# Order of the start-up DMA loads and placement of the second weight split in the first normalisation loop

A Trainium2 kernel in raw Bass, reviewed for correctness before it was run.

## The reference

~~~python
import jax, jax.numpy as jnp
from jax import lax
import numpy as np
D_MODEL = 1024
BATCH = 1
SEQ = 512
DEPTH = 2
N_META = 16
EPS = 1e-6
D_FF = 4 * D_MODEL
A_HEADS = 4
A_DQK = D_MODEL // 8
A_DV = D_MODEL // 4
A_CHUNK = 64
B_WIDTH = D_MODEL
B_BLOCKS = 8
B_BLOCK = B_WIDTH // B_BLOCKS
CONV_W = 4
LRU_C = 8.0
C_HEADS = 8
C_Q_LORA = 3 * D_MODEL // 8
C_KV_LORA = D_MODEL // 4
C_NOPE = 64
C_ROPE = 32
C_V = 64
ROPE_THETA = 10000.0
D_HEADS = 8
D_HD = 64
ATT_BLOCK = 128
N_EVEN = (DEPTH + 1) // 2
N_ODD = DEPTH // 2
EVEN_SIZES = (A_HEADS * A_DQK, A_HEADS * A_DQK, A_HEADS * A_DV, A_HEADS * A_DV, A_HEADS, A_HEADS, B_WIDTH, B_WIDTH)
ODD_SIZES = (C_Q_LORA, C_KV_LORA, C_ROPE, D_HEADS * D_HD, D_HEADS * D_HD, D_HEADS * D_HD, D_HEADS)
P_EVEN = sum(EVEN_SIZES)
P_ODD = sum(ODD_SIZES)
kernel_name = "hybrid_mlstm_rglru_mla_fox_trunk"
def rmsnorm(x, g):
    xf = x.astype(jnp.float32)
    y = xf * lax.rsqrt(jnp.mean(xf * xf, axis=-1, keepdims=True) + EPS) * g.astype(jnp.float32)
    return y.astype(x.dtype)
def split_cols(z, sizes):
    out, start = [], 0
    for s in sizes:
        out.append(z[..., start:start + s])
        start += s
    return out
def pad_time(a, n, value=0.0):
    widths = [(0, 0), (0, 0), (n, 0)] + [(0, 0)] * (a.ndim - 3)
    return jnp.pad(a, widths, constant_values=value)
def to_heads(a, n_heads, d):
    b, t, _ = a.shape
    return a.reshape(b, t, n_heads, d).transpose(0, 2, 1, 3)
def from_heads(a):
    b, h, t, d = a.shape
    return a.transpose(0, 2, 1, 3).reshape(b, t, h * d)
def rope(x, pos):
    half = x.shape[-1] // 2
    freqs = ROPE_THETA ** (-jnp.arange(half, dtype=jnp.float32) / half)
    ang = pos[:, None, :, None].astype(jnp.float32) * freqs
    cos, sin = jnp.cos(ang), jnp.sin(ang)
    xf = x.astype(jnp.float32)
    x1, x2 = xf[..., :half], xf[..., half:]
    return jnp.concatenate([x1 * cos - x2 * sin, x1 * sin + x2 * cos], axis=-1).astype(x.dtype)
def mlstm_chunkwise(q, k, v, logi, logf):
    bn, nh, tp, dqk = q.shape
    dv = v.shape[-1]
    nc = tp // A_CHUNK
    def chunks(a):
        a = a.astype(jnp.float32).reshape(bn, nh, nc, A_CHUNK, *a.shape[3:])
        return jnp.moveaxis(a, 2, 0)
    causal = jnp.tril(jnp.ones((A_CHUNK, A_CHUNK), dtype=bool))
    def step(carry, inp):
        c_state, n_state, m_state = carry
        qj, kj, vj, ij, fj = inp
        b = jnp.cumsum(fj, axis=-1)
        dmat = jnp.where(causal, b[..., :, None] - b[..., None, :] + ij[..., None, :], -jnp.inf)
        inter = b + m_state[..., None]
        m_row = jnp.maximum(inter, jnp.max(dmat, axis=-1))
        w_intra = jnp.exp(dmat - m_row[..., None])
        w_inter = jnp.exp(inter - m_row)
        s = jnp.einsum('bhtd,bhsd->bhts', qj, kj) * w_intra
        num = (w_inter[..., None] * jnp.einsum('bhtd,bhde->bhte', qj, c_state)
               + jnp.einsum('bhts,bhse->bhte', s, vj))
        den = w_inter * jnp.einsum('bhtd,bhd->bht', qj, n_state) + jnp.sum(s, axis=-1)
        h = num / jnp.maximum(jnp.abs(den), jnp.exp(-m_row))[..., None]
        g = b[..., -1]
        dk = g[..., None] - b + ij
        m_new = jnp.maximum(g + m_state, jnp.max(dk, axis=-1))
        wk = jnp.exp(dk - m_new[..., None])
        sc = jnp.exp(g + m_state - m_new)
        c_new = sc[..., None, None] * c_state + jnp.einsum('bhs,bhsd,bhse->bhde', wk, kj, vj)
        n_new = sc[..., None] * n_state + jnp.einsum('bhs,bhsd->bhd', wk, kj)
        return (c_new, n_new, m_new), h
    init = (jnp.zeros((bn, nh, dqk, dv), jnp.float32),
            jnp.zeros((bn, nh, dqk), jnp.float32),
            jnp.zeros((bn, nh), jnp.float32))
    _, hs = lax.scan(step, init, (chunks(q), chunks(k), chunks(v), chunks(logi), chunks(logf)))
    return jnp.moveaxis(hs, 0, 2).reshape(bn, nh, tp, dv)
def causal_depthwise_conv(x, w, b):
    k, c = w.shape
    y = lax.conv_general_dilated(x, w[:, None, :], window_strides=(1,), padding=[(k - 1, 0)],
                                 dimension_numbers=('NWC', 'WIO', 'NWC'), feature_group_count=c)
    return y + b
def rglru(x, w_a, b_a, w_x, b_x, lam):
    bn, t, w = x.shape
    xb = x.reshape(bn, t, B_BLOCKS, B_BLOCK)
    r = jax.nn.sigmoid(jnp.einsum('btgi,gij->btgj', xb, w_a).reshape(bn, t, w) + b_a)
    i = jax.nn.sigmoid(jnp.einsum('btgi,gij->btgj', xb, w_x).reshape(bn, t, w) + b_x)
    log_a = -LRU_C * r.astype(jnp.float32) * jax.nn.softplus(-lam.astype(jnp.float32))
    a = jnp.exp(log_a)
    u = jnp.sqrt(-jnp.expm1(2.0 * log_a)) * (i * x).astype(jnp.float32)
    def combine(left, right):
        a1, u1 = left
        a2, u2 = right
        return a1 * a2, a2 * u1 + u2
    _, h = lax.associative_scan(combine, (a, u), axis=1)
    return h.astype(x.dtype)
def blocked_causal_attention(q, k, v, scale, n_pad, fcum=None):
    bn, nh, tp, _ = q.shape
    nb = tp // ATT_BLOCK
    kpos = jnp.arange(tp)
    kvalid = kpos >= n_pad
    def one_block(i):
        start = i * ATT_BLOCK
        qb = lax.dynamic_slice_in_dim(q, start, ATT_BLOCK, axis=2)
        qpos = start + jnp.arange(ATT_BLOCK)
        logits = jnp.einsum('bhqd,bhkd->bhqk', qb, k, preferred_element_type=jnp.float32) * scale
        if fcum is not None:
            fq = lax.dynamic_slice_in_dim(fcum, start, ATT_BLOCK, axis=2)
            logits = logits + (fq[..., :, None] - fcum[..., None, :])
        mask = (kpos[None, :] <= qpos[:, None]) & (kvalid[None, :] | (kpos[None, :] == qpos[:, None]))
        p = jax.nn.softmax(jnp.where(mask, logits, -jnp.inf), axis=-1)
        return jnp.einsum('bhqk,bhkd->bhqd', p.astype(v.dtype), v)
    out = lax.map(one_block, jnp.arange(nb))
    return jnp.moveaxis(out, 0, 2).reshape(bn, nh, tp, v.shape[-1])
def even_mixer(h, ln, w_in, b_if, a_norm_g, conv_w, conv_b, w_ra, b_ra, w_rx, b_rx, lam, w_out):
    bn, t, _ = h.shape
    z = rmsnorm(h, ln) @ w_in
    q, k, v, o, ig, fg, xb, gb = split_cols(z, EVEN_SIZES)
    q = to_heads(q, A_HEADS, A_DQK)
    k = to_heads(k, A_HEADS, A_DQK) * (A_DQK ** -0.5)
    v = to_heads(v, A_HEADS, A_DV)
    gates = (jnp.concatenate([ig, fg], axis=-1) + b_if).astype(jnp.float32)
    logi = gates[..., :A_HEADS].transpose(0, 2, 1)
    logf = jax.nn.log_sigmoid(gates[..., A_HEADS:]).transpose(0, 2, 1)
    pad = A_CHUNK - N_META
    ha = mlstm_chunkwise(pad_time(q, pad), pad_time(k, pad), pad_time(v, pad),
                         pad_time(logi, pad, -jnp.inf), pad_time(logf, pad))[:, :, pad:]
    ha = rmsnorm(ha.astype(h.dtype), a_norm_g) * jax.nn.sigmoid(to_heads(o, A_HEADS, A_DV))
    xc = causal_depthwise_conv(xb, conv_w, conv_b)
    hb = rglru(xc, w_ra, b_ra, w_rx, b_rx, lam) * jax.nn.gelu(gb)
    return jnp.concatenate([from_heads(ha), hb], axis=-1) @ w_out
def odd_mixer(h, pos_full, ln, w_in, b_f, g_qa, g_kva, w_uq, w_ukv, g_qn, g_qr, g_kn, g_kr,
              g_fq, g_fk, w_out):
    bn, t, _ = h.shape
    z = rmsnorm(h, ln) @ w_in
    cq, ckv, kr, fq, fk, fv, ff = split_cols(z, ODD_SIZES)
    pad = ATT_BLOCK - N_META
    q = to_heads(rmsnorm(cq, g_qa) @ w_uq, C_HEADS, C_NOPE + C_ROPE)
    kv = to_heads(rmsnorm(ckv, g_kva) @ w_ukv, C_HEADS, C_NOPE + C_V)
    q_nope = rmsnorm(q[..., :C_NOPE], g_qn)
    q_rope = rope(rmsnorm(q[..., C_NOPE:], g_qr), pos_full)
    k_nope = rmsnorm(kv[..., :C_NOPE], g_kn)
    k_rope = rope(rmsnorm(kr, g_kr)[:, None], pos_full)
    q_mla = jnp.concatenate([q_nope, q_rope], axis=-1)
    k_mla = jnp.concatenate([k_nope, jnp.broadcast_to(k_rope, (bn, C_HEADS, t, C_ROPE))], axis=-1)
    v_mla = kv[..., C_NOPE:]
    hc = blocked_causal_attention(pad_time(q_mla, pad), pad_time(k_mla, pad), pad_time(v_mla, pad),
                                  (C_NOPE + C_ROPE) ** -0.5, pad)[:, :, pad:]
    qf = rmsnorm(to_heads(fq, D_HEADS, D_HD), g_fq)
    kf = rmsnorm(to_heads(fk, D_HEADS, D_HD), g_fk)
    vf = to_heads(fv, D_HEADS, D_HD)
    logf = jax.nn.log_sigmoid((ff + b_f).astype(jnp.float32)).transpose(0, 2, 1)
    fcum = jnp.cumsum(pad_time(logf, pad), axis=-1)
    hd = blocked_causal_attention(pad_time(qf, pad), pad_time(kf, pad), pad_time(vf, pad),
                                  D_HD ** -0.5, pad, fcum)[:, :, pad:]
    return jnp.concatenate([from_heads(hc), from_heads(hd)], axis=-1) @ w_out
def sqrelu_mlp(h, ln, w1, w2):
    return jnp.square(jax.nn.relu(rmsnorm(h, ln) @ w1)) @ w2
def setup_inputs(seed: int = 0) -> dict:
    key = jax.random.key(seed)
    ks = iter(jax.random.split(key, 48))
    nrm = lambda shape, s: jax.random.normal(next(ks), shape, jnp.float32) * s
    gain = lambda shape: 1.0 + nrm(shape, 0.02)
    ne, no = N_EVEN, N_ODD
    x = jax.random.normal(next(ks), (BATCH, SEQ, D_MODEL), jnp.float32)
    positions = (jnp.arange(SEQ, dtype=jnp.int32)[None, :]
                 + jax.random.randint(next(ks), (BATCH, 1), 0, 1024, dtype=jnp.int32))
    meta = nrm((N_META, D_MODEL), 1.0)
    ev_ln = gain((ne, D_MODEL))
    ev_w_in = nrm((ne, D_MODEL, P_EVEN), D_MODEL ** -0.5)
    ev_b_if = jnp.concatenate([nrm((ne, A_HEADS), 0.1),
                               3.0 + 3.0 * jax.random.uniform(next(ks), (ne, A_HEADS))], axis=-1)
    ev_a_norm = gain((ne, A_DV))
    ev_conv_w = nrm((ne, CONV_W, B_WIDTH), CONV_W ** -0.5)
    ev_conv_b = nrm((ne, B_WIDTH), 0.01)
    ev_w_ra = nrm((ne, B_BLOCKS, B_BLOCK, B_BLOCK), B_BLOCK ** -0.5)
    ev_b_ra = nrm((ne, B_WIDTH), 0.01)
    ev_w_rx = nrm((ne, B_BLOCKS, B_BLOCK, B_BLOCK), B_BLOCK ** -0.5)
    ev_b_rx = nrm((ne, B_WIDTH), 0.01)
    a0 = jax.random.uniform(next(ks), (ne, B_WIDTH), jnp.float32, 0.9, 0.999)
    s0 = a0 ** (1.0 / LRU_C)
    ev_lam = jnp.log(s0) - jnp.log1p(-s0)
    ev_w_out = nrm((ne, A_HEADS * A_DV + B_WIDTH, D_MODEL), (A_HEADS * A_DV + B_WIDTH) ** -0.5)
    od_ln = gain((no, D_MODEL))
    od_w_in = nrm((no, D_MODEL, P_ODD), D_MODEL ** -0.5)
    od_b_f = 2.0 + nrm((no, D_HEADS), 0.5)
    od_g_qa = gain((no, C_Q_LORA))
    od_g_kva = gain((no, C_KV_LORA))
    od_w_uq = nrm((no, C_Q_LORA, C_HEADS * (C_NOPE + C_ROPE)), C_Q_LORA ** -0.5)
    od_w_ukv = nrm((no, C_KV_LORA, C_HEADS * (C_NOPE + C_V)), C_KV_LORA ** -0.5)
    od_g_qn = gain((no, C_NOPE))
    od_g_qr = gain((no, C_ROPE))
    od_g_kn = gain((no, C_NOPE))
    od_g_kr = gain((no, C_ROPE))
    od_g_fq = gain((no, D_HD))
    od_g_fk = gain((no, D_HD))
    od_w_out = nrm((no, C_HEADS * C_V + D_HEADS * D_HD, D_MODEL), (C_HEADS * C_V + D_HEADS * D_HD) ** -0.5)
    mlp_ln = gain((DEPTH, D_MODEL))
    w_ff1 = nrm((DEPTH, D_MODEL, D_FF), D_MODEL ** -0.5)
    w_ff2 = nrm((DEPTH, D_FF, D_MODEL), D_FF ** -0.5)
    return {"x": x, "positions": positions, "meta": meta,
            "ev_ln": ev_ln, "ev_w_in": ev_w_in, "ev_b_if": ev_b_if, "ev_a_norm": ev_a_norm,
            "ev_conv_w": ev_conv_w, "ev_conv_b": ev_conv_b, "ev_w_ra": ev_w_ra, "ev_b_ra": ev_b_ra,
            "ev_w_rx": ev_w_rx, "ev_b_rx": ev_b_rx, "ev_lam": ev_lam, "ev_w_out": ev_w_out,
            "od_ln": od_ln, "od_w_in": od_w_in, "od_b_f": od_b_f, "od_g_qa": od_g_qa,
            "od_g_kva": od_g_kva, "od_w_uq": od_w_uq, "od_w_ukv": od_w_ukv, "od_g_qn": od_g_qn,
            "od_g_qr": od_g_qr, "od_g_kn": od_g_kn, "od_g_kr": od_g_kr, "od_g_fq": od_g_fq,
            "od_g_fk": od_g_fk, "od_w_out": od_w_out,
            "mlp_ln": mlp_ln, "w_ff1": w_ff1, "w_ff2": w_ff2}
def reference(x, positions, meta,
              ev_ln, ev_w_in, ev_b_if, ev_a_norm, ev_conv_w, ev_conv_b, ev_w_ra, ev_b_ra,
              ev_w_rx, ev_b_rx, ev_lam, ev_w_out,
              od_ln, od_w_in, od_b_f, od_g_qa, od_g_kva, od_w_uq, od_w_ukv, od_g_qn, od_g_qr,
              od_g_kn, od_g_kr, od_g_fq, od_g_fk, od_w_out,
              mlp_ln, w_ff1, w_ff2):
    bn = x.shape[0]
    h = jnp.concatenate([jnp.broadcast_to(meta.astype(x.dtype), (bn, N_META, D_MODEL)), x], axis=1)
    meta_pos = jnp.broadcast_to(jnp.arange(N_META, dtype=jnp.int32)[None, :], (bn, N_META))
    pos_full = jnp.concatenate([meta_pos, positions + N_META], axis=1)
    for layer in range(DEPTH):
        if layer % 2 == 0:
            e = layer // 2
            h = h + even_mixer(h, ev_ln[e], ev_w_in[e], ev_b_if[e], ev_a_norm[e], ev_conv_w[e],
                               ev_conv_b[e], ev_w_ra[e], ev_b_ra[e], ev_w_rx[e], ev_b_rx[e],
                               ev_lam[e], ev_w_out[e])
        else:
            o = layer // 2
            h = h + odd_mixer(h, pos_full, od_ln[o], od_w_in[o], od_b_f[o], od_g_qa[o], od_g_kva[o],
                              od_w_uq[o], od_w_ukv[o], od_g_qn[o], od_g_qr[o], od_g_kn[o],
                              od_g_kr[o], od_g_fq[o], od_g_fk[o], od_w_out[o])
        h = h + sqrelu_mlp(h, mlp_ln[layer], w_ff1[layer], w_ff2[layer])
    return h[:, N_META:]
_drawn_inputs = setup_inputs
def setup_inputs(seed=0):
    import zlib
    import numpy as np
    out = dict(_drawn_inputs(seed))
    spreads = {}
    factors = {'ev_ln': 3.26,
     'ev_a_norm': 6.977,
     'ev_b_ra': 8.0,
     'ev_b_rx': 8.0,
     'od_ln': 8.0,
     'od_g_qa': 8.0,
     'od_g_kva': 8.0,
     'od_g_qn': 8.0,
     'od_g_qr': 8.0,
     'od_g_kn': 8.0,
     'od_g_kr': 8.0,
     'od_g_fq': 8.0,
     'od_g_fk': 8.0}
    for name, (base, spread) in spreads.items():
        noise = np.random.default_rng([zlib.crc32(name.encode()), seed]).standard_normal(out[name].shape)
        drawn = base * np.exp(spread * noise) if base else spread * noise
        out[name] = __import__('jax').numpy.asarray(drawn.astype(out[name].dtype))
    for name, factor in factors.items():
        out[name] = (out[name] * factor).astype(out[name].dtype)
    return out
~~~

## The kernel before

This version passed the check below.

Parts that the change does not touch are left out, as marked.

~~~python
import numpy as np
import concourse.bass as bass
from concourse import mybir
from contextlib import ExitStack
P = 128
D_MODEL, SEQ, N_META = 1024, 512, 16
T = N_META + SEQ
HALF = T // 2
KT = D_MODEL // P
D_FF = 4 * D_MODEL
QUARTERS = D_FF // D_MODEL
A_HEADS, A_DQK, A_DV = 4, 128, 256
HEADS, C_NOPE, C_ROPE, HD = 8, 64, 32, 64
Q_LORA, KV_LORA = 384, 256
EPS = 1e-6
BLOCKS = [(i, min(P, T - i)) for i in range(0, T, P)]
NB = len(BLOCKS)
MASKED = -1e30
TILE = 8 * P
S_RG = 0
S_GATES = S_RG + 2 * KT
S_QK = S_GATES + 1
S_V = S_QK + 8
S_O = S_V + 8
S_OUT0 = S_O + 8
S_MLP0 = S_OUT0 + 16
S_LORA = S_MLP0 + 64
S_KRFF = S_LORA + 5
S_FQK = S_KRFF + 1
S_FV = S_FQK + 8
S_UQ = S_FV + 4
S_UK = S_UQ + 3
S_UV = S_UK + 1
S_OUT1 = S_UV + 1
S_MLP1 = S_OUT1 + 8
S_END = S_MLP1 + 64
Y_RG = 0
Y_GATES = Y_RG + 16
Y_QK = Y_GATES + 1
Y_V = Y_QK + 8
Y_O = Y_V + 8
Y_OUT0 = Y_O + 8
Y_MLP0 = Y_OUT0 + 8
Y_LORA = Y_MLP0 + 64
Y_KRFF = Y_LORA + 5
Y_FQK = Y_KRFF + 1
Y_FV = Y_FQK + 8
Y_UQ = Y_FV + 4
Y_UK = Y_UQ + 6
Y_UV = Y_UK + 4
# ... lines 51 to 53 left out
R_HB = R_X0 + KT
R_HA = R_HB + KT
# ... lines 56 to 58 left out
R_LORA = R_X2 + KT
R_ATT_D = R_LORA + 5
R_ATT_C = R_ATT_D + 4
R_X3 = R_ATT_C + 4
R_MLP1 = R_X3 + KT
COLS = {}
# ... lines 65 to 71 left out
N_COLS = sum(w for _, w in COLS.values())
C_IDENT, C_ONES, C_BLK64, C_BLK32, C_ROT, C_MASK_ST, C_MASK_TS, C_SEL = range(8)
STEPS = [("norm", Y_FQK + k, P, C_BLK64, "g_fq" if k < 4 else "g_fk", HD if k < 4 else 1) for k in range(8)]
# ... lines 75 to 79 left out
N_STEPS = len(STEPS)
KR_STEP, V_STEP = 8, 9
D_STEPS, C_NORMS = 13, 15
MAX_UNITS = [(i, 0, P * (i + 1) + N_META) for i in range(3)] + [(3, 0, HALF), (3, HALF, HALF)]
# ... lines 84 to 109 left out
N_CONST = C_SEL + A_HEADS
def trunk(nc, h_in, positions, stream, gate_w, cols_in, const_in, out):
    F32, F32R, BF16, I32 = mybir.dt.float32, mybir.dt.float32r, mybir.dt.bfloat16, mybir.dt.int32
    ALU, ACT, AX = mybir.AluOpType, mybir.ActivationFunctionType, mybir.AxisListType
    ctx = ExitStack()
    with ctx:
        def sb(name, shape, dt=F32, scope=ctx):
            return scope.enter_context(nc.sbuf_tensor(name, shape, dt))
        def sem(name):
            return ctx.enter_context(nc.semaphore(name))
        h = sb("h", [P, KT, T])
        a_hi, a_lo = sb("a_hi", [P, KT, T], F32R), sb("a_lo", [P, KT, T], F32R)
        b_hi, b_lo = sb("b_hi", [P, KT, T], F32R), sb("b_lo", [P, KT, T], F32R)
        raw = sb("raw", [P, 4, TILE])
        w_hi, w_lo = sb("w_hi", [P, 2, TILE], F32R), sb("w_lo", [P, 2, TILE], F32R)
        cols = sb("cols", [P, N_COLS])
# ... lines 126 to 148 left out
        N_PT = SEQ + sum(T - t0 for t0, _ in BLOCKS[1:])
        N_ST = N_PT + N_META
# ... lines 151 to 163 left out
        stg = sb("stg", [P, 4, T], F32, odd)
        maxes = sb("maxes", [P, 2, 5, HEADS], F32, odd)
        odd.close()
        od2 = ExitStack()
        sb("pad_aug", [P, 2 * HEADS * T], F32, od2)
        lora_sq = sb("lora_sq", [P, 5, T], F32, od2)
        sb("pad_vp", [P, NB * 4 * 192 - 5 * T], F32, od2)
        lora = sb("lora", [P, 5, T], F32, od2)
        od2.close()
        g_f, g_l, g_i, g_F, g_m = tmp[0:HEADS, 0], tmp[0:HEADS, 1], sq[0:HEADS, 0], sq[0:HEADS, 1], sq_sum[0:HEADS]
        o_f, o_l, o_zero = gate_row[0:HEADS], stg[0:HEADS, 3], stg[0:HEADS, 2]
        o_hi = gate_row[0:HEADS].bitcast(F32R)
        g_pos = sq_sum[:].bitcast(I32)
        rope_t = sq_sum
        angle, turns = lora[:, 0], lora[:, 1]
        q_of, k_of = (q_aug, a_hi), (k_aug, a_lo)
        uv = (sq[:, 0], sq[:, 1], stg[:, 2], stg[:, 3])
        lora_rs = (lora_sq[:, 0], lora_sq[:, 3])
        neg_max = (sq_sum[0:HEADS, 0:SEQ], stg[0:HEADS, 1, 0:SEQ])
        prod = ctx.enter_context(nc.psum_tensor("prod", [P, 2, 1024], F32))
        aux = ctx.enter_context(nc.psum_tensor("aux", [P, 2048], F32))
        names = ["h_loaded0", "h_loaded1", "h_loaded2", "h_loaded3", "cols_loaded", "const_loaded", "wr_loaded", "raw_full0", "raw_full1", "raw_full2",
                 "raw_full3", "w_hi_ready", "w_lo_ready", "w_used", "part_ready", "psum_free", "operand_ready",
                 "a_hi_ready", "sq_ready", "sq_summed", "stat_ready", "ms_ready", "rstd_ready", "h_ready",
                 "dve_chain", "act_chain", "pool_chain", "bf_ready", "sp4_ready", "lam_e_ready",
                 "conv0_ready", "xc_ready", "gates_ready", "sig_ready", "tanh_ready", "sqrt_ready", "den_ready", "rden_ready",
                 "ix_ready", "sd_ready", "decay_ready", "u_ready", "hs_ready", "hb_ready", "gsq_ready",
                 "gz_ready", "gsig_ready", "gelu_ready", "split_hi", "zero_ready",
                 "gf_ready", "gl_ready", "rows_ready", "ccol_psum", "ccol_ready", "bc_ready", "abc_ready",
                 "em_ready", "diag_ready", "expw_ready", "expd_ready", "s_ready", "st_ready", "acc_ready", "absden_ready",
                 "hn_ready", "hnsq_ready", "hstat_ready", "hms_ready", "hrs_ready", "head_done",
                 "osig_ready", "osig_raw", "ha_ready", "vt_ready", "v_copied", "relu_ready", "hid_ready",
                 "trig_pos", "trig_ready", "trig_arg", "lsq_ready", "lstat_ready", "lms_ready", "lrs_ready",
                 "ln_ready", "fF_ready", "fgf_ready", "fgl_ready", "augF", "aug_one",
                 "item_sq", "item_stat", "item_ms", "item_rs", "item_done", "item_rot", "item_dma0", "item_dma1",
                 "item_dma2", "item_dma3", "norm_dma0", "norm_dma1", "norm_dma2", "norm_dma3", "rope_ready", "fhi_ready", "flo_ready",
                 "logit_ready", "max_ready", "maxes_ready", "mxrow_ready", "mxneg_ready", "mx_dma0", "mx_dma1", "l_ready", "p_ready",
                 "o_ready", "inv_l_ready", "ot_ready", "ot_free", "stored", "pos_loaded"]
        S = {n: sem(n) for n in names}
        h_loaded = [S[f"h_loaded{i}"] for i in range(4)]
        raw_full = [S[f"raw_full{i}"] for i in range(4)]
        mx_dma = [S["mx_dma0"], S["mx_dma1"]]
        item_dma = [S[f"item_dma{i}"] for i in range(4)]
        norm_dma = [S[f"norm_dma{i}"] for i in range(4)]
        def cm(i, rows_=P, width=P):
            return const[0:rows_, i * P:i * P + width]
        def col(name, j=0, rows_=P, p0=0):
            c = COLS[name][0] + j
            return cols[p0:p0 + rows_, c:c + 1]
        def two(ap):
            return ap.rearrange("p (b n) -> p b n", b=2)
        def slot_of(y):
            return 1 if Y_O <= y < Y_OUT0 else y % 2
        def slot(y, rows_=P, p0=0):
            return prod[p0:p0 + rows_, slot_of(y)].rearrange("p (b n) -> p b n", b=2)[:, :, 0:HALF]
        def slot_real(y):
            return prod[:, y % 2, 512:512 + SEQ]
        def aux_two(b, rows_=P):
            return aux[0:rows_, b * 512:(b + 2) * 512].rearrange("p (b n) -> p b n", b=2)[:, :, 0:HALF]
        def v_bank(j, base):
            return 0 if base == 8 else (j % 2) * 1024
        def max_bank(k):
            return (aux[:, 1024 + k % 2 * 512:1536 + k % 2 * 512] if k < HEADS * len(MAX_UNITS) else
                    prod[:, k % 2, 512:1024])
        def units(with_meta_queries):
            found, off = [], 0
            for j, (t0, rows_) in enumerate(BLOCKS):
                first = max(t0, N_META)
                found.append((j, first, T - first, off, t0 + rows_ - first))
                off += T - first
            if with_meta_queries:
                found.append((0, 0, N_META, off, N_META))
            return found
        def triangle(mask, j, first, n):
            at = first - BLOCKS[j][0]
            return mask[0:BLOCKS[j][1], at:at + n]
        N_OFF, N_DIAG = sum(n > diag for _, _, n, _, diag in units(True)), NB + 1
        def head_sums(e):
            real = prod[:, 0, e * 512:e * 512 + SEQ] if e < 2 else aux[:, 0:SEQ]
            return aux[:, 512 + e * N_META:512 + (e + 1) * N_META], real
        block = ctx.enter_context(nc.Block())
        @block.sync
        def _(sp):
            sp.dma_start(cols[:], cols_in).then_inc(S["cols_loaded"], 16)
            h_v = h_in.rearrange("(m p) t -> p m t", p=P)
            for m in range(0, KT, 2):
                sp.dma_start(h[:, m:m + 2], h_v[:, m:m + 2]).then_inc(h_loaded[m // 2], 16)
                if m == 0:
                    sp.dma_start(raw[:, 0], stream[0]).then_inc(raw_full[0], 16)
            for n in range(1, 4):
                sp.dma_start(raw[:, n], stream[n]).then_inc(raw_full[n], 16)
            sp.dma_start(const[:], const_in).then_inc(S["const_loaded"], 16)
            sp.dma_start(wr[:].rearrange("p (g n) -> p g n", n=P), gate_w.rearrange("g p n -> p g n")).then_inc(
                S["wr_loaded"], 16)
            def load(first, iterations):
                with sp.Fori(0, iterations) as i:
                    row = sp.snap(i * 4 + first)
                    for j in range(4):
                        sp.wait_ge(S["w_lo_ready"], i * 4 + (first + j - 3))
                        sp.dma_start(raw[:, j], stream[bass.ds(row + j, 1)].rearrange("a p n -> p (a n)")).then_inc(
                            raw_full[j], 16)
            load(4, (S_END - 4) // 4)
        @block.gpsimd
        def _(pool):
            chain = [0]
            def link(ins):
                chain[0] += 1
                ins.then_inc(S["pool_chain"], 1)
                pool.wait_ge(S["pool_chain"], chain[0])
            def sum_squares(base, t0):
                for m in range(KT):
                    pool.wait_ge(S["sq_ready"], base + m + 1)
                    if m == 0:
                        nc.gpsimd.tensor_copy(sq_sum[:, t0:], sq[:, 0, t0:]).then_inc(S["sq_summed"], 1)
                    else:
                        pool.wait_ge(S["sq_summed"], base + m)
                        nc.gpsimd.tensor_tensor(sq_sum[:, t0:], sq_sum[:, t0:], sq[:, m % 2, t0:], ALU.add).then_inc(
                            S["sq_summed"], 1)
            nc.gpsimd.memset(xb[:, 0:3], 0.0).then_inc(S["zero_ready"], 1)
            sum_squares(0, 0)
            for g in range(KT + 1):
                if g:
                    j, b = g - 1, (g - 1) % 2
                    pool.wait_ge(S["sig_ready"], j + 1)
                    nc.gpsimd.tensor_tensor(gate_i[:, b], gate_i[:, b], xc[:, b], ALU.mult).then_inc(S["ix_ready"], 1)
                    pool.wait_ge(S["gsig_ready"], j + 1)
                    nc.gpsimd.tensor_tensor(gel[:, b], gel[:, b], gb[:, b], ALU.mult).then_inc(S["gelu_ready"], 1)
                if g < KT:
                    b = g % 2
                    pool.wait_ge(S["gsq_ready"], g + 1)
                    link(nc.gpsimd.tensor_scalar(gel[:, b], gel[:, b], 0.044715, 1.0, ALU.mult, ALU.add))
                    nc.gpsimd.tensor_tensor(gel[:, b], gel[:, b], gb[:, b], ALU.mult).then_inc(S["gz_ready"], 1)
            sum_squares(KT, 0)
            def mlp(y0, r0, t0, q, sq_base):
                for j in range(8):
                    pool.wait_ge(S["psum_free"], y0 + j + 1 + q * 16)
                    nc.gpsimd.tensor_tensor(tmp[:, j % 2, t0:], tmp[:, j % 2, t0:], tmp[:, j % 2, t0:],
                                            ALU.mult).then_inc(S["hid_ready"], 1)
            with pool.Fori(0, QUARTERS - 1) as q:
                mlp(Y_MLP0, 0, 0, q, None)
            mlp(Y_MLP0, 0, 0, QUARTERS - 1, None)
            sum_squares(2 * KT, 0)
            pool.wait_ge(S["stat_ready"], 3)
            nc.gpsimd.iota(g_pos[:, 0:N_META], pattern=[[1, N_META]], base=0, channel_multiplier=0).then_inc(
                S["trig_pos"], 1)
            for s in range(C_NORMS):
                if STEPS[s][0] == "value":
                    continue
                if s == KR_STEP:
                    pool.wait_ge(S["w_used"], S_FV + 4)
                group = 0 if s < KR_STEP else 1
                pool.wait_ge(S["item_done"], item_of(s) + 1)
                src = kr if s == KR_STEP else stg[:, s % 4]
                which, moves = item_moves(s)
                for hd, row, at, n in moves:
                    pool.dma_start((q_of if which == "q" else k_of)[group][row:row + n, hd].bitcast(F32), src[at:at + n]).then_inc(
                        item_dma[s % 4], 16)
            sum_squares(3 * KT, N_META)
            with pool.Fori(0, QUARTERS - 1) as q:
                mlp(Y_MLP1, 0, N_META, q, None)
            mlp(Y_MLP1, 0, N_META, QUARTERS - 1, None)
        @block.scalar
        def _(act):
            chain = [0]
            def link(ins):
                chain[0] += 1
                ins.then_inc(S["act_chain"], 1)
                act.wait_ge(S["act_chain"], chain[0])
            def split_weights(nb, i4=0):
                act.wait_ge(raw_full[nb % 4], 16 * (nb // 4 + 1) + i4 * 16)
                if nb >= 2:
                    act.wait_ge(S["w_used"], nb - 1 + i4 * 4)
                nc.scalar.activation(w_hi[:, nb % 2], raw[:, nb % 4], ACT.Copy).then_inc(S["w_hi_ready"], 1)
            def next_operand(m, base, gain, hi, t0):
                if base == 2 * KT:
                    act.wait_ge(S["h_ready"], m + 1)
                elif base:
                    act.wait_ge(S["psum_free"], {KT: Y_OUT0, 3 * KT: Y_OUT1}[base] + m + 1)
                nc.scalar.activation(hi[:, m, t0:], h[:, m, t0:], ACT.Copy, scale=col(gain, m)).then_inc(
                    S["a_hi_ready"], 1)
                if m >= 2:
                    act.wait_ge(S["sq_summed"], base + m - 1)
                nc.scalar.activation(sq[:, m % 2, t0:], h[:, m, t0:], ACT.Square).then_inc(S["sq_ready"], 1)
            def log_and_exp():
                nc.scalar.preload_act_table_set("natural_log_exp_and_others")
            def mean_square(k, power, t0=0):
                log_and_exp()
                act.wait_ge(S["stat_ready"], k + 1)
                if t0:
                    o, i = inv_ms[:, t0:], aux[:, 0:SEQ]
                else:
                    o, i = two(inv_ms[:]), aux_two(0)
                link(nc.scalar.activation(o, i, ACT.Ln, bias=col("eps"), scale=1.0 / D_MODEL))
                nc.scalar.activation(inv_ms[:, t0:], inv_ms[:, t0:], ACT.Exp, scale=power).then_inc(S["ms_ready"], 1)
            act.wait_ge(S["cols_loaded"], 16)
            lam = cols[:, COLS["lam"][0]:COLS["lam"][0] + KT]
            link(nc.scalar.activation(spt[:, 0], lam, ACT.Abs))
            nc.scalar.activation(spt[:, 0], spt[:, 0], ACT.Exp, scale=-1.0).then_inc(S["lam_e_ready"], 1)
            for m in range(KT):
                act.wait_ge(h_loaded[m // 2], 16)
                next_operand(m, 0, "ev_ln", a_hi, 0)
                if m < 2:
                    split_weights(m)
            mean_square(0, -0.5)
            def gates(j):
                b = j % 2
                act.wait_ge(S["gates_ready"], j + 1)
                if j == 0:
                    act.wait_ge(S["sp4_ready"], 1)
                else:
                    act.wait_ge(S["decay_ready"], j)
                if j >= 2:
                    act.wait_ge(S["hs_ready"], j - 1)
                nc.scalar.activation(two(gate_r[:]), aux_two(0), ACT.Sigmoid, bias=col("b_ra", j)).then_inc(
                    S["act_chain"], 1)
                chain[0] += 1
                nc.scalar.activation(two(gate_i[:, b]), aux_two(2), ACT.Sigmoid, bias=col("b_rx", j)).then_inc(
                    S["sig_ready"], 1)
                act.wait_ge(S["gz_ready"], j + 1)
                nc.scalar.activation(gel[:, b], gel[:, b], ACT.Sigmoid, scale=float(2.0 * np.sqrt(2.0 / np.pi))
                                     ).then_inc(S["gsig_ready"], 1)
                act.wait_ge(S["act_chain"], chain[0])
                nc.scalar.activation(sqrt_t[:, b], gate_r[:], ACT.Tanh, scale=sp4[:, j:j + 1]).then_inc(
                    S["tanh_ready"], 1)
            def decays(j):
                nc.scalar.activation(decay[:, j % 2], gate_r[:], ACT.Exp, scale=sp8[:, j:j + 1]).then_inc(
                    S["decay_ready"], 1)
            def root(j):
                act.wait_ge(S["tanh_ready"], j + 1)
                nc.scalar.activation(sqrt_t[:, j % 2], sqrt_t[:, j % 2], ACT.Sqrt).then_inc(S["sqrt_ready"], 1)
            def hb_high(j):
                act.wait_ge(S["hb_ready"], j + 1)
                nc.scalar.activation(b_hi[:, j], hs[:, j % 2], ACT.Copy).then_inc(S["split_hi"], 1)
            for g in range(KT):
                split_weights(2 * g + 2)
                act.wait_ge(S["psum_free"], 2 * g + 1)
                if g == 0:
                    act.wait_ge(S["zero_ready"], 1)
                if g >= 2:
                    act.wait_ge(S["ix_ready"], g - 1)
                nc.scalar.activation(xc[:, g % 2], xb[:, 0:T], ACT.Identity, bias=col("conv_b", g),
                                     scale=col("conv_w", g)).then_inc(S["conv0_ready"], 1)
                if g >= 2:
                    hb_high(g - 2)
                if g:
                    gates(g - 1)
                    decays(g - 1)
                split_weights(2 * g + 3)
                if g:
                    root(g - 1)
                act.wait_ge(S["psum_free"], 2 * g + 2)
                if g >= 2:
                    act.wait_ge(S["hb_ready"], g - 1)
                nc.scalar.activation(gel[:, g % 2], gb[:, g % 2], ACT.Square).then_inc(S["gsq_ready"], 1)
            split_weights(S_GATES + 2)
            hb_high(KT - 2)
            gates(KT - 1)
            decays(KT - 1)
            root(KT - 1)
            split_weights(S_QK + 2)
            act.wait_ge(S["const_loaded"], 16)
            nc.scalar.activation(ident_bf[:], cm(C_IDENT), ACT.Copy).then_inc(S["bf_ready"], 1)
            nc.scalar.activation(mask_st_bf[:], cm(C_MASK_ST), ACT.Copy).then_inc(S["bf_ready"], 1)
            nc.scalar.activation(mask_ts_bf[:], cm(C_MASK_TS), ACT.Copy).then_inc(S["bf_ready"], 1)
            log_and_exp()
            act.wait_ge(S["gf_ready"], 1)
            link(nc.scalar.activation(g_l[0:A_HEADS], g_f[0:A_HEADS], ACT.Abs, bias=col("b_f", 0, A_HEADS)))
            link(nc.scalar.activation(g_l[0:A_HEADS], g_l[0:A_HEADS], ACT.Exp, scale=-1.0))
            nc.scalar.activation(g_l[0:A_HEADS], g_l[0:A_HEADS], ACT.Ln, bias=1.0).then_inc(S["gl_ready"], 1)
            hb_high(KT - 1)
            for j in range(1, 8):
                split_weights(S_QK + 2 + j)
            def copy_v(j, dst_last, dst_full, base, pairs=False):
                act.wait_ge(S["vt_ready"], base + j + 1)
                a = v_bank(j, base)
                src = aux[0:BLOCKS[-1][1], a:a + P]
                nc.scalar.activation(dst_last, src if not pairs else src.rearrange("p (c n) -> p c n", c=2), ACT.Copy)
                src = aux[:, a + 512:a + 1024].rearrange("p (b n) -> p b n", b=4)
                if pairs:
                    for b in range(4):
                        last = nc.scalar.activation(dst_full[:, b], src[:, b].rearrange("p (c n) -> p c n", c=2),
                                                    ACT.Copy)
                else:
                    last = nc.scalar.activation(dst_full, src, ACT.Copy)
                last.then_inc(S["v_copied"], 1)
            mu = units(True)
            def offsets(hd):
                b = hd % 2
                act.wait_ge(S["bc_ready"], 2 * hd + 1)
                nc.scalar.activation(two(abc[:, b]), aux_two(2), ACT.Copy).then_inc(S["abc_ready"], 1)
            def off_diagonal(hd):
                b = hd % 2
# ... lines 456 to 628 left out
                act.dma_start(q_of[group][row:row + 1, :, N_META:].bitcast(F32),
                              neg_max[group]).then_inc(mx_dma[group], 16)
            def inverse_sum(gh):
                lo_, hi_ = (0, HD) if gh % 2 == 0 else (HD, 0)
                x = stg[lo_:lo_ + HD, 0, 0:SEQ]
                act.wait_ge(S["o_ready"], gh + 1)
                link(nc.scalar.activation(x, prod[hi_:hi_ + HD, gh % 2, 0:SEQ], ACT.Ln))
                nc.scalar.activation(x, x, ACT.Exp, scale=-1.0).then_inc(S["inv_l_ready"], 1)
            def attend(group):
                for hd in range(HEADS):
                    gh = group * HEADS + hd
                    if hd % 2 == 1 and hd > 1:
                        pair_hi(group, hd // 2 - 1)
                    if hd >= 2:
                        act.wait_ge(S["o_ready"], gh - 1)
                    for u, (j, t0, n, off, _) in enumerate(au):
                        act.wait_ge(S["l_ready"], gh * NB + u + 1)
                        bank = (gh * NB + u) % 4
                        nc.scalar.activation(pt[0:BLOCKS[j][1], hd % 2, off:off + n],
                                             aux[0:BLOCKS[j][1], bank * 512:bank * 512 + n], ACT.Exp).then_inc(
                            S["p_ready"], 1)
                    if hd:
                        inverse_sum(gh - 1)
                inverse_sum(group * HEADS + HEADS - 1)
                if group == 0:
                    max_row(1, C_NOPE + C_ROPE)
                    for j in range(4):
                        copy_pair(j, 12)
                pair_hi(group, 3)
            def pair_hi(group, pair):
                k = group * 4 + pair
                act.wait_ge(S["ot_ready"], 2 * k + 2)
                nc.scalar.activation(b_hi[:, out_tile(group, pair), N_META:], tmp[:, pair % 2, 0:SEQ],
                                     ACT.Copy).then_inc(S["split_hi"], 1)
            max_row(0, HD + 2)
            split_weights(S_UV + 2)
            attend(0)
            attend(1)
            for m in range(KT):
                split_weights(S_OUT1 + 2 + m)
                next_operand(m, 3 * KT, "mlp_ln1", a_hi, N_META)
            mean_square(3, -1.0, N_META)
            with act.Fori(0, QUARTERS - 1) as q:
                mlp(S_MLP1, Y_MLP1, 32, N_META, q)
            mlp(S_MLP1, Y_MLP1, 32, N_META, QUARTERS - 1, 1)
            out_v = out.rearrange("(m p) t -> p m t", p=P)
            for m in range(KT):
                act.wait_ge(S["h_ready"], KT + m + 1)
                act.dma_start(out_v[:, m], h[:, m, N_META:]).then_inc(S["stored"], 16)
            act.wait_ge(S["stored"], 16 * KT)
        @block.vector
        def _(dve):
            chain = [0]
            def link(ins):
                chain[0] += 1
                ins.then_inc(S["dve_chain"], 1)
                dve.wait_ge(S["dve_chain"], chain[0])
            def split_weights(nb, i4=0):
                dve.wait_ge(S["w_hi_ready"], nb + 1 + i4 * 4)
                nc.vector.tensor_tensor(w_lo[:, nb % 2], raw[:, nb % 4], w_hi[:, nb % 2].bitcast(F32),
                                        ALU.subtract).then_inc(S["w_lo_ready"], 1)
            def next_operand(m, base, gain, hi, lo, t0):
                dve.wait_ge(S["a_hi_ready"], base + m + 1)
                nc.vector.scalar_tensor_tensor(out=lo[:, m, t0:], in0=h[:, m, t0:], scalar=col(gain, m),
                                               in1=hi[:, m, t0:].bitcast(F32), op0=ALU.mult,
                                               op1=ALU.subtract).then_inc(S["operand_ready"], 1)
            def split_low(lo, hi, full, hi_count):
                dve.wait_ge(S["split_hi"], hi_count)
                nc.vector.tensor_tensor(lo, full, hi.bitcast(F32), ALU.subtract).then_inc(S["operand_ready"], 1)
            dve.wait_ge(S["lam_e_ready"], 1)
            lam = cols[:, COLS["lam"][0]:COLS["lam"][0] + KT]
            link(nc.vector.tensor_scalar(spt[:, 1], spt[:, 0], 2.0, None, ALU.add))
            link(nc.vector.reciprocal(spt[:, 1], spt[:, 1]))
            link(nc.vector.tensor_tensor(spt[:, 1], spt[:, 0], spt[:, 1], ALU.mult))
            link(nc.vector.tensor_tensor(spt[:, 2], spt[:, 1], spt[:, 1], ALU.mult))
            link(nc.vector.tensor_scalar(spt[:, 3], spt[:, 2], 1.0 / 15, None, ALU.mult))
            for k in (13, 11, 9, 7, 5, 3):
                link(nc.vector.scalar_tensor_tensor(out=spt[:, 3], in0=spt[:, 3], scalar=1.0 / k, in1=spt[:, 2],
                                                    op0=ALU.add, op1=ALU.mult))
            link(nc.vector.scalar_tensor_tensor(out=spt[:, 3], in0=spt[:, 3], scalar=1.0, in1=spt[:, 1],
                                                op0=ALU.add, op1=ALU.mult))
            link(nc.vector.tensor_scalar(spt[:, 4], lam, -1.0, 0.0, ALU.mult, ALU.max))
            link(nc.vector.scalar_tensor_tensor(out=spt[:, 3], in0=spt[:, 3], scalar=2.0, in1=spt[:, 4],
                                                op0=ALU.mult, op1=ALU.add))
            nc.vector.tensor_scalar(sp8[:], spt[:, 3], -8.0, None, ALU.mult)
            nc.vector.tensor_scalar(sp4[:], spt[:, 3], 4.0, None, ALU.mult).then_inc(S["sp4_ready"], 1)
            for m in range(KT):
                dve.wait_ge(h_loaded[m // 2], 16)
                next_operand(m, 0, "ev_ln", a_hi, a_lo, 0)
                if m < 2:
                    split_weights(m)
            dve.wait_ge(S["ms_ready"], 1)
            def recurrence(j):
                b = j % 2
                dve.wait_ge(S["decay_ready"], j + 1)
                dve.wait_ge(S["sqrt_ready"], j + 1)
                link(nc.vector.scalar_tensor_tensor(out=sqrt_t[:, b], in0=decay[:, b], scalar=1.0, in1=sqrt_t[:, b],
                                                    op0=ALU.add, op1=ALU.mult))
                dve.wait_ge(S["ix_ready"], j + 1)
                nc.vector.tensor_tensor(gate_i[:, b], gate_i[:, b], sqrt_t[:, b], ALU.mult).then_inc(S["u_ready"], 1)
                if j >= 2:
                    dve.wait_ge(S["operand_ready"], R_HB + j - 1)
                dve.wait_ge(S["u_ready"], j + 1)
                nc.vector.tensor_tensor_scan(hs[:, b], decay[:, b], gate_i[:, b], 0.0, ALU.mult, ALU.add).then_inc(
                    S["hs_ready"], 1)
                dve.wait_ge(S["gelu_ready"], j + 1)
                dve.wait_ge(S["hs_ready"], j + 1)
                nc.vector.tensor_tensor(hs[:, b], hs[:, b], gel[:, b], ALU.mult).then_inc(S["hb_ready"], 1)
            def hb_low(j):
                split_low(b_lo[:, j], b_hi[:, j], hs[:, j % 2], j + 1)
            for g in range(KT):
                b = g % 2
                dve.wait_ge(S["w_used"], 2 * g + 1)
                if g:
                    dve.wait_ge(S["xc_ready"], g)
                nc.vector.tensor_tensor(two(xb[:, 3:T + 3]), slot(2 * g), two(rstd[:]), ALU.mult).then_inc(
                    S["psum_free"], 1)
                split_weights(2 * g + 2)
                dve.wait_ge(S["conv0_ready"], g + 1)
                for j in (1, 2):
                    link(nc.vector.scalar_tensor_tensor(out=xc[:, b], in0=xb[:, j:j + T],
                                                        scalar=col("conv_w", j * KT + g), in1=xc[:, b], op0=ALU.mult,
                                                        op1=ALU.add))
                nc.vector.scalar_tensor_tensor(out=xc[:, b], in0=xb[:, 3:3 + T], scalar=col("conv_w", 3 * KT + g),
                                               in1=xc[:, b], op0=ALU.mult, op1=ALU.add).then_inc(S["xc_ready"], 1)
                if g >= 2:
                    hb_low(g - 2)
                dve.wait_ge(S["w_used"], 2 * g + 2)
                if g >= 2:
                    dve.wait_ge(S["gelu_ready"], g - 1)
                nc.vector.tensor_tensor(two(gb[:, b]), slot(2 * g + 1), two(rstd[:]), ALU.mult).then_inc(
                    S["psum_free"], 1)
                split_weights(2 * g + 3)
                if g:
                    recurrence(g - 1)
            dve.wait_ge(S["w_used"], S_GATES + 1)
            link(nc.vector.tensor_tensor(two(g_i[0:A_HEADS]), slot(Y_GATES, A_HEADS), two(rstd[0:A_HEADS]), ALU.mult))
            nc.vector.tensor_tensor(two(g_f[0:A_HEADS]), slot(Y_GATES, A_HEADS, 32), two(rstd[32:32 + A_HEADS]),
                                    ALU.mult).then_inc(S["psum_free"], 1)
            dve.wait_ge(S["psum_free"], Y_GATES + 1)
            nc.vector.memset(g_m[0:A_HEADS], 0.0).then_inc(S["gf_ready"], 1)
            split_weights(S_GATES + 2)
            hb_low(KT - 2)
            def gate_rows():
                r = slice(0, A_HEADS)
                link(nc.vector.tensor_scalar(g_i[r], g_i[r], col("b_i", 0, A_HEADS), None, ALU.add))
                dve.wait_ge(S["gl_ready"], 1)
                link(nc.vector.tensor_scalar(g_f[r], g_f[r], col("b_f", 0, A_HEADS), 0.0, ALU.add, ALU.min))
                link(nc.vector.tensor_tensor(g_l[r], g_f[r], g_l[r], ALU.subtract))
                link(nc.vector.tensor_tensor_scan(g_F[r], g_l[r], g_m[r], 0.0, ALU.add, ALU.add))
                link(nc.vector.tensor_tensor_scan(g_m[r], g_l[r], g_i[r], 0.0, ALU.add, ALU.max))
                link(nc.vector.tensor_tensor(g_i[r], g_i[r], g_F[r], ALU.subtract))
                link(nc.vector.tensor_tensor(g_F[r], g_F[r], g_m[r], ALU.subtract))
                nc.vector.tensor_scalar(g_m[r], g_m[r], -1.0, None, ALU.mult).then_inc(S["rows_ready"], 1)
            for j in range(8):
                dve.wait_ge(S["w_used"], S_QK + j + 1)
                nc.vector.tensor_tensor(two(qk[:, j]), slot(Y_QK + j), two(rstd[:]), ALU.mult).then_inc(
                    S["psum_free"], 1)
                split_weights(S_QK + 2 + j)
                if j == 0:
                    recurrence(KT - 1)
                elif j == 1:
                    hb_low(KT - 1)
                elif j == 2:
                    gate_rows()
            mu = units(True)
            def diagonal(hd):
                b = hd % 2
                dve.wait_ge(S["abc_ready"], hd + 1)
                if hd == 0:
                    dve.wait_ge(S["ccol_ready"], 1)
                    dve.wait_ge(S["const_loaded"], 16)
                for j, t0, n, off, diag in mu:
                    if diag:
                        rows_ = BLOCKS[j][1]
                        nc.vector.scalar_tensor_tensor(
                            out=expw[0:rows_, b, off:off + diag], in0=abc[0:rows_, b, t0:t0 + diag],
                            scalar=ccol[0:rows_, j * A_HEADS + hd:j * A_HEADS + hd + 1],
                            in1=triangle(cm(C_MASK_ST), j, t0, diag), op0=ALU.add, op1=ALU.add).then_inc(S["diag_ready"], 1)
            for j in range(8):
# ... lines 809 to 915 left out
            HI = 2 * KT + KT * QUARTERS
# ... lines 917 to 1099 left out
        def _(pe):
            FULL = ((0, 0, HALF), (512, HALF, HALF))
            REAL = ((512, N_META, SEQ),)
# ... lines 1103 to 1118 left out
            A, B, C = (a_hi, a_lo), (b_hi, b_lo), (c_hi, c_lo)
# ... lines 1120 to 1462 left out
def _columns(x):
# ... lines 1464 to 1473 left out
    for name in ("g_qn", "g_qr", "g_kn", "g_kr", "g_fq", "g_fk"):
        g = x["od_" + name].reshape(-1)
        put(name, np.tile(g, P // g.size))
# ... lines 1477 to 1481 left out
    c[:, COLS["freq"][0]] = np.tile(freqs.astype(np.float32), P // half)
# ... lines 1483 to 1498 left out
def kernel(**inputs):
# ... lines 1500 to 1512 left out
    args = [nc.dram_tensor(n, a.shape, mybir.dt.from_np(a.dtype), kind="ExternalInput").ap()
            for n, a in arrays.items()]
    args.append(nc.dram_tensor("out_t", (D_MODEL, SEQ), mybir.dt.float32, kind="ExternalOutput").ap())
# ... lines 1516 to 1520 left out
~~~

## The change

The change reorders the start-up of the trunk so that loads arrive closer to when they are needed. The sync queue now sends `const` and `wr` between the later weight tiles instead of after all of them. ScalarE and VectorE split weight tile 1 at the fifth step of the first operand loop instead of the second, so the operand work on `h` at the third to fifth steps does not wait behind a tile that arrives after all of `h`.

~~~diff
--- before.py
+++ after.py
@@ -249,13 +249,14 @@
             for m in range(0, KT, 2):
                 sp.dma_start(h[:, m:m + 2], h_v[:, m:m + 2]).then_inc(h_loaded[m // 2], 16)
                 if m == 0:
                     sp.dma_start(raw[:, 0], stream[0]).then_inc(raw_full[0], 16)
-            for n in range(1, 4):
-                sp.dma_start(raw[:, n], stream[n]).then_inc(raw_full[n], 16)
+            sp.dma_start(raw[:, 1], stream[1]).then_inc(raw_full[1], 16)
             sp.dma_start(const[:], const_in).then_inc(S["const_loaded"], 16)
+            sp.dma_start(raw[:, 2], stream[2]).then_inc(raw_full[2], 16)
             sp.dma_start(wr[:].rearrange("p (g n) -> p g n", n=P), gate_w.rearrange("g p n -> p g n")).then_inc(
                 S["wr_loaded"], 16)
+            sp.dma_start(raw[:, 3], stream[3]).then_inc(raw_full[3], 16)
             def load(first, iterations):
                 with sp.Fori(0, iterations) as i:
                     row = sp.snap(i * 4 + first)
                     for j in range(4):
@@ -361,10 +362,10 @@
             nc.scalar.activation(spt[:, 0], spt[:, 0], ACT.Exp, scale=-1.0).then_inc(S["lam_e_ready"], 1)
             for m in range(KT):
                 act.wait_ge(h_loaded[m // 2], 16)
                 next_operand(m, 0, "ev_ln", a_hi, 0)
-                if m < 2:
-                    split_weights(m)
+                if m in (0, 4):
+                    split_weights(m // 4)
             mean_square(0, -0.5)
             def gates(j):
                 b = j % 2
                 act.wait_ge(S["gates_ready"], j + 1)
@@ -714,10 +715,10 @@
             nc.vector.tensor_scalar(sp4[:], spt[:, 3], 4.0, None, ALU.mult).then_inc(S["sp4_ready"], 1)
             for m in range(KT):
                 dve.wait_ge(h_loaded[m // 2], 16)
                 next_operand(m, 0, "ev_ln", a_hi, a_lo, 0)
-                if m < 2:
-                    split_weights(m)
+                if m in (0, 4):
+                    split_weights(m // 4)
             dve.wait_ge(S["ms_ready"], 1)
             def recurrence(j):
                 b = j % 2
                 dve.wait_ge(S["decay_ready"], j + 1)
~~~

## The check

The check is the build for the chip, then a run in the instruction-level simulator with its race detector on. The run must end, and the outputs must be finite and agree with the reference within bounds. The ways it can end:

A. it passes
B. a data race: two accesses to the same memory (SBUF, PSUM or DRAM) that nothing orders, a PSUM bank conflict among them
C. a semaphore race: a wait that different increments can meet, or an increment or clear that is not ordered with a wait and can change what the wait sees
D. deadlock or hang: instructions wait on each other for ever, whether the build finds the cycle, the simulator stops, or the run times out
E. NaN or inf turns up in an output or on the way
F. wrong values: finite, but they differ from the reference by more than the check allows
G. a read of memory that was never written or still holds another tile's data, or an access out of bounds
H. the build refuses the kernel: no space, an operand or instruction that the hardware rules do not allow, or a check of the builder such as low-precision accumulation
I. the chip stops the program with an error

## The review, before the run

The change touches two things: the order of five DMA issues on the sync queue, and the trip at which ScalarE and VectorE run `split_weights(1)`.

**DMA order.** The new sequence is cols, h0, raw0, h1, h2, h3, raw1, const, raw2, wr, raw3. None of these issues has a wait in front of it, so the sync engine cannot block inside the preamble. The Trainium skill's "DMA: Bandwidth & Descriptors" says that issue order on a queue gives no completion order, so only semaphores count. Each moved transfer keeps its own one: `raw_full[1]`, `raw_full[2]`, `raw_full[3]`, `const_loaded`, `wr_loaded`. No semaphore is shared by two transfers in flight. Slot and stream index still agree in `raw[:, n]` and `stream[n]` for n = 1, 2, 3.

**Consumers of the moved loads.**
- Raw tiles: `act.wait_ge(raw_full[nb % 4], 16 * (nb // 4 + 1) + i4 * 16)` asks 16 for nb 1, 2, 3. VectorE reads `raw` only after `w_hi_ready`, which ScalarE raises after that wait.
- `const`: the visible readers wait for `const_loaded` at 16, ScalarE before `ident_bf` and VectorE in `diagonal(0)`. TensorE's waits are not shown, but the change does not alter them or the load's semaphore.
- `wr`: its only visible signal is still `wr_loaded`. `const` still precedes `wr`.

**Refill loop.** For the first trip, slot j waits for `w_lo_ready` at j + 1. That is the completion of VectorE's split of tile j, which itself followed ScalarE's read. The second increment of `raw_full[j]` therefore cannot start until the wait at 16 has been met. Moving split 1 later only delays the refill of slot 1.

**Split counts.** `if m in (0, 4): split_weights(m // 4)` gives nb = 0 and nb = 1 exactly once on each engine. `w_hi_ready` and `w_lo_ready` are each 2 at the end of the loop, as before. The next calls remain `split_weights(2)` and `split_weights(3)` at g = 0. Both changed calls have nb < 2, so neither waits for `w_used`.

**Deadlock hunt.** ScalarE at m = 4 needs `h_loaded[2]`, then `sq_summed` at 3. Pool reaches 3 from `sq_ready` at 3, which ScalarE raised at m = 2. ScalarE then needs `raw_full[1]`, which nothing gates.

VectorE at m = 4 waits for `a_hi_ready` 5, then `w_hi_ready` 2. ScalarE issues both without waiting for VectorE in this loop. Both engines changed the same trip, so their orders match.

If TensorE wants tile 1 before it produces the first statistic, split 1 still comes before `mean_square(0, -0.5)` on ScalarE and before `ms_ready` on VectorE. No cycle appears. Tile 2 was already behind those waits.

**Transitive ordering.** Previously `w_lo_ready` ≥ 2 came after two operands; now it comes after five. `w_lo_ready` ≥ 1 is unchanged. The completed loop still covers eight operands and two splits, so a later wait that leaned on VectorE order gets at least as much.

**Buffers.** `w_hi[:, 1]` and `w_lo[:, 1]` get their first write here, so there is no earlier reader to protect. `sq[:, m % 2]` is still guarded by `sq_summed`. `raw`, `w_hi` and `w_lo` are allocated in the whole-kernel scope and are not aliased by the moved work.

**Numerics, shapes, build.** The same instructions run on the same operands. Copy, Square and the subtraction do not depend on the moved position. No new allocation or operand form appears.

The place that deserves the least trust is TensorE's hidden opening: its wait for `const` before the statistic, and its order of tile 0, tile 1 and the statistic. Every arrangement compatible with the earlier pass still works.

Chances: A 95%, B 1.5%, C 0.7%, D 1.5%, E 0.2%, F 0.5%, G 0.3%, H 0.2%, I 0.1%.

Forecast: A

## The result

The version passed the check.

## Which parts matter

Each of these was run through the same check:

- the change without its part at lines 253 to 258 (from `for n in range(1, 4):`) of the kernel before: passed the check
- the change without its part at lines 365 to 366 (from `if m < 2:`) of the kernel before: passed the check
- the change without its part at lines 718 to 719 (from `if m < 2:`) of the kernel before: passed the check

## Why

**DMA order.** The preamble on the sync queue contains no wait, so no load's issue waits for another load's semaphore. The skill's DMA page ("DMA: Bandwidth & Descriptors") says that issue order does not order completion. Safety therefore rests on each load having its own semaphore and on its readers waiting for the full count.

The loads of the reordered stretch raise `raw_full[1]`, `const_loaded`, `raw_full[2]`, `wr_loaded` and `raw_full[3]`. ScalarE waits `act.wait_ge(raw_full[nb % 4], 16 * (nb // 4 + 1) + i4 * 16)`, which asks for 16 for tiles 1 to 3. VectorE's `split_weights` reads `raw` after `dve.wait_ge(S["w_hi_ready"], nb + 1 + i4 * 4)`. The version without the reordering also passed. A small slip would be one semaphore counted across several of these loads: increments of a later load could then meet a wait for an earlier one. Not run.

**Tile numbers.** At m = 0 and m = 4, `split_weights(m // 4)` gives tiles 0 and 1, once each per engine. `w_hi_ready` and `w_lo_ready` still reach 2 in the loop, and the next call is still `split_weights(2)`. Leaving the argument as `m` would have asked for tile 4 at m = 4. ScalarE would then wait for `w_used` at 3 with tiles 1 and 2 never split; by reading that should be a hang, though TensorE's waits are left out above. Not run.

**The two engines.** In code order, ScalarE's second split stands at m = 4, after a wait for `sq_summed` at 3. Pool reaches 3 from `sq_ready` at 3, which ScalarE raised at m = 2. Nothing ScalarE waits for in this loop comes from VectorE, so VectorE can only be delayed.

The runs confirm this:
- With VectorE's part left out, VectorE waits at m = 1 for `w_hi_ready` at 2. ScalarE raises it at m = 4 without needing VectorE. It passed.
- With ScalarE's part left out, `w_hi_ready` reaches 2 early and VectorE uses it at m = 4. It passed.

So the two halves need not move together.

**Refill of slot 1.** The refill loop's first trip waits at j = 1 for `w_lo_ready` at i * 4 + (4 + 1 - 3) = 2. That is the end of VectorE's split of tile 1, the last read of that tile in `raw[:, 1]` in the code shown. The split moved and the refill follows it. A refill released by `w_hi_ready` alone could overwrite `raw` while VectorE still reads it. Not run.

**Order lost by the move.** Split 1 used to precede VectorE's third operand; now it follows the fifth. Code that took `operand_ready` at 3 to 5 as proof that tile 1 was split would lose that proof. TensorE's opening is left out above, but the run with the race detector on passed, so no such reliance was found.

**Not settled.** No timing is shown, so nothing says whether start-up got faster. No run with two of the three parts left out is shown, apart from the kernel before, which lacks all three. Whether split 1 could move past `mean_square(0, -0.5)` depends on lines left out and was not run.

## On a chip

A simulator pass does not show every order in which the start-up loads may land on a chip; the skill's DMA page says that completion is not FIFO per issuing engine and that only the full 16 means all data has landed. The visible consumers wait for that full count on a semaphore of the load's own, directly or through an increment of ScalarE that follows such a wait, so for them another arrival order should by the code cost only time; TensorE's waits are left out above. No chip run is shown, and the gain in start-up time is open as well.

## The review in hindsight

The forecast was right. The deciding step was that ScalarE "issues both without waiting for VectorE in this loop", together with the count of one increment per tile and one semaphore per load.

Three remarks were weaker than they sounded. "Both engines changed the same trip, so their orders match" reads as if the match mattered; the runs with only one engine moved passed, so it does not. "`const` still precedes `wr`" does not settle the order of completion, as the review itself had said of issue order.

Apart from the state at the end of the loop, the paragraph on transitive ordering looked in one direction only: what `w_lo_ready` at 2 now implies about operands. The other direction weakened, since operands 3 to 5 no longer imply that tile 1 has been split. "Every arrangement compatible with the earlier pass still works" was therefore too broad: a TensorE wait on `operand_ready` alone could have passed before and failed now. The run, not the argument, closed that.

## What to carry to other kernels

When loads on one queue are reordered, check that each load in flight has its own semaphore, or shares one that its readers wait on for the total, and that each reader waits for the full count, itself or through an engine that has; issue order is not completion order. When a producer and its follower on another engine are moved, list what the producer waits for: here, in the loop concerned, it waited for nothing of the follower's, and moving either half alone also passed. Check an instruction move in both directions, both what its semaphore now implies and what other semaphores no longer imply about it.
